# A change to a kernel

A Trainium2 kernel in raw Bass. Each change is traced through the code before it is run; then its result is given, and at the end why.

## The inputs

From the reference program:

~~~python
D_MODEL = 1024
BATCH = 1
SEQ = 2048
DEPTH = 1
D_MIX = D_MODEL
DN_WIDTH = D_MIX // 2
DN_HEADS = 4
DN_HEAD_DIM = DN_WIDTH // DN_HEADS
DN_CONV = 4
DN_CHUNK = 64
CF_WIDTH = D_MIX - DN_WIDTH
CF_KERNEL = 31
IN_COLS = 4 * DN_WIDTH + 2 * DN_HEADS + 2 * CF_WIDTH
N_GROUPS = 8
EXPERTS_PER_GROUP = 8
N_EXPERTS = N_GROUPS * EXPERTS_PER_GROUP
TOP_K = 2
D_EXPERT = D_MODEL // 2
MOE_BLOCK = 128
EPS = 1e-6
N_MOD = 6
kernel_name = "hybrid_deltanet_conformer_hmoe_block"
F32 = jnp.float32
_drawn_inputs = setup_inputs
def setup_inputs(seed: int = 0) -> dict:
    key = jax.random.key(seed)
    ks = jax.random.split(key, 32)
    L, D = DEPTH, D_MODEL
    nrm = lambda k, shape, s: jax.random.normal(k, shape, F32) * s
    gain = lambda k, shape: 1.0 + 0.02 * jax.random.normal(k, shape, F32)
    dt = jnp.exp(jax.random.uniform(ks[7], (L, DN_HEADS), F32) * (math.log(0.1) - math.log(1e-3)) + math.log(1e-3))
    return {
        "x": nrm(ks[0], (BATCH, SEQ, D), 1.0),
        "c": nrm(ks[1], (BATCH, D), 1.0),
        "w_ada": nrm(ks[2], (L, D, N_MOD * D), 0.5 * D ** -0.5),
        "b_ada": nrm(ks[3], (L, N_MOD * D), 0.02),
        "norm_pre_mix": gain(ks[4], (L, D)),
        "norm_post_mix": gain(ks[5], (L, D)),
        "w_in": nrm(ks[6], (L, D, IN_COLS), D ** -0.5),
        "dn_conv_w": nrm(ks[8], (L, DN_CONV, 3 * DN_WIDTH), DN_CONV ** -0.5),
        "dn_a_log": jnp.log(jax.random.uniform(ks[9], (L, DN_HEADS), F32, 1.0, 16.0)),
        "dn_dt_bias": dt + jnp.log(-jnp.expm1(-dt)),
        "dn_norm_w": gain(ks[10], (L, DN_HEAD_DIM)),
        "cf_pw1_b": nrm(ks[11], (L, 2 * CF_WIDTH), 0.02),
        "cf_dw_w": nrm(ks[12], (L, CF_KERNEL, CF_WIDTH), CF_KERNEL ** -0.5),
        "cf_dw_b": nrm(ks[13], (L, CF_WIDTH), 0.02),
        "cf_ln_w": gain(ks[14], (L, CF_WIDTH)),
        "cf_ln_b": nrm(ks[15], (L, CF_WIDTH), 0.02),
        "w_out": nrm(ks[16], (L, D_MIX, D), D_MIX ** -0.5),
        "norm_pre_ffn": gain(ks[17], (L, D)),
        "norm_post_ffn": gain(ks[18], (L, D)),
        "w_router_group": nrm(ks[19], (L, D, N_GROUPS), D ** -0.5),
        "b_router_group": nrm(ks[20], (L, N_GROUPS), 0.01),
        "w_router_expert": nrm(ks[21], (L, D, N_EXPERTS), D ** -0.5),
        "b_router_expert": nrm(ks[22], (L, N_EXPERTS), 0.01),
        "w_gate": nrm(ks[23], (L, N_EXPERTS, D, D_EXPERT), D ** -0.5),
        "w_up": nrm(ks[24], (L, N_EXPERTS, D, D_EXPERT), D ** -0.5),
        "w_down": nrm(ks[25], (L, N_EXPERTS, D_EXPERT, D), D_EXPERT ** -0.5),
    }
def setup_inputs(seed=0):
    import zlib
    import numpy as np
    out = dict(_drawn_inputs(seed))
    spreads = {}
    factors = {'cf_ln_b': 2.693, 'norm_post_ffn': 8.0, 'b_router_expert': 2.887}
    for name, (base, spread) in spreads.items():
        noise = np.random.default_rng([zlib.crc32(name.encode()), seed]).standard_normal(out[name].shape)
        drawn = base * np.exp(spread * noise) if base else spread * noise
        out[name] = __import__('jax').numpy.asarray(drawn.astype(out[name].dtype))
    for name, factor in factors.items():
        out[name] = (out[name] * factor).astype(out[name].dtype)
    return out
~~~

## The kernel

This version passes the check below. Parts that the changes do not touch are left out, as marked.

~~~python
from contextlib import ExitStack
import numpy as np
import concourse.bass as bass
from concourse import mybir
from concourse.alu_op_type import AluOpType as ALU
P = 128
SEQ, D = 2048, 1024
NCH = SEQ // P
KD = D // P
HEADS, HD = 4, 128
DNW = HEADS * HD
CFW = D - DNW
# ... lines 13 to 18 left out
NG, EPG = 8, 8
NE = NG * EPG
NR = NG + NE
DE = 512
KE = DE // P
EPS = 1e-6
# ... lines 25 to 34 stand in the diff
AXX = mybir.AxisListType.X
CH_C, CH_NPRE, CH_NFFN = 0, KD, 2 * KD
CH_DNW = 3 * KD
CH_CFB = CH_DNW + QKVG * DNT
# ... lines 39 to 42 left out
C_ID, C_UI, C_US, C_LS, C_ONE, C_LV = 0, 1, 2, 3, 4, 5
C_MATS = 5 + LEVELS
R_ADA, R_NPM, R_NPF = 0, 6 * D, 7 * D
R_DNN = 8 * D
# ... lines 47 to 52 left out
def build_setup(nc, ctx, t, dram):
    with ExitStack() as own:
        def sb(name, shape, dt=F32):
            return own.enter_context(nc.sbuf_tensor(name, shape, dt))
        def sem(name):
            return t.ctx.enter_context(nc.semaphore(name))
        mod = sb("mod", [P, 6 * D])
# ... lines 60 to 62 left out
        g2 = sb("g2", [P, D])
        cols = sb("modcols", [P, 4, KD])
        pa = [own.enter_context(nc.psum_tensor(f"ada_ps{s}", [P, 512], F32)) for s in range(2)]
        pt = [own.enter_context(nc.psum_tensor(f"modT_ps{s}", [P, KD, P], F32)) for s in range(2)]
        params_in, rows_in, w_in_loaded = sem("params_in"), sem("rows_in"), sem("w_in_loaded")
        wa_in = [sem("wa_in0"), sem("wa_in1")]
        c_silu, c_spread, ada_ps, ada_added = sem("c_silu"), sem("c_spread"), sem("ada_ps"), sem("ada_added")
        modT_ps, modT_read, tail, decay_exp = sem("modT_ps"), sem("modT_read"), sem("setup_tail"), sem("decay_exp")
        g2_out = sem("g2_out")
        NA = 6 * D // 512
        COLS = (0, 1, 3, 4)
        block = own.enter_context(nc.Block())
        @block.sync
        def _(sp):
            sp.dma_start(t.chp[:], dram["chp"]).then_inc(params_in, 16)
            sp.dma_start(t.cst[:], dram["cst"]).then_inc(params_in, 16)
# ... lines 79 to 87 left out
        def _(act):
# ... lines 89 to 92 left out
            act.dma_start(mod[:], row(R_ADA, 6 * D)).then_inc(rows_in, 16)
            act.dma_start(t.G1[:], row(R_NPM, D)).then_inc(rows_in, 16)
            act.dma_start(g2[:], row(R_NPF, D)).then_inc(rows_in, 16)
# ... lines 96 to 107 left out
        def _(pe):
# ... lines 109 to 117 left out
            for q, m in enumerate(COLS):
                if q >= 2:
                    pe.wait_ge(modT_read, q - 1)
                for k in range(KD):
                    part = mod[:, m * D:(m + 1) * D]
                    part = part[:, k * P:(k + 1) * P] if m < 3 else part.rearrange("p (q k) -> p k q", k=KD)[:, k, :]
                    mm = pe.transpose(pt[q % 2][:, k, :], part, t.cst[:, C_ID, :])
                mm.then_inc(modT_ps, 1)
        @block.vector
        def _(dve):
# ... lines 128 to 135 left out
            dve.scalar_tensor_tensor(t.G1[:], t.G1[:], ROOT_D, mod[:, 2 * D:3 * D], ALU.mult, ALU.mult).then_inc(tail, 1)
            dve.scalar_tensor_tensor(g2[:], g2[:], ROOT_D, mod[:, 5 * D:6 * D], ALU.mult, ALU.mult).then_inc(tail, 1)
# ... lines 138 to 148 left out
            dve.tensor_scalar(t.dnn[:], t.dnn[:], float(HD) ** 0.5, None, ALU.mult)
# ... lines 150 to 152 left out
def build_mixer(nc, t, dram):
    sems = []
    with ExitStack() as own:
        def sb(name, shape, dt=F32):
            return own.enter_context(nc.sbuf_tensor(name, shape, dt))
        def sem(name):
            sems.append(nc.alloc_semaphore(name))
            return sems[-1]
        xin = sb("xin", [P, D])
        junk = sb("junk", [P, D], BF16)
        hT = sb("hT", [P, KD, P])
# ... lines 164 to 171 left out
        h2n = sb("h2n", [P, D])
# ... lines 173 to 179 left out
        T, N, Pm, S = (sb(n, [P, HEADS, P]) for n in ("T", "N", "Pm", "S"))
# ... lines 181 to 196 left out
        def ps(name, shape):
            return own.enter_context(nc.psum_tensor(name, shape, F32))
# ... lines 199 to 205 left out
        (x_loaded, x_ss, x_var, x_rstd, xn_ready, xnT_ps, hT_ready) = map(sem, (
            "x_loaded", "x_ss", "x_var", "x_rstd", "xn_ready", "xnT_ps", "hT_ready"))
        (cfa_ps, cfb_ps, q_ps, k_ps, v_ps, z_ps, ba_ps) = map(sem, (
            "cfa_ps", "cfb_ps", "q_ps", "k_ps", "v_ps", "z_ps", "ba_ps"))
        (cfa_evac, cfb_evac, q_evac, k_evac, v_evac, z_evac) = map(sem, (
            "cfa_evac", "cfb_evac", "q_evac", "k_evac", "v_evac", "z_evac"))
        halo_dn, halo_cf, glu_done, cf_tap, dn_tap, z_ready = map(sem, (
            "halo_dn", "halo_cf", "glu_done", "cf_tap", "dn_tap", "z_ready"))
        (ba_biased, ba_neg, ba_exp, ba_ln, beta_den, softplus, g_ready, gU_ready, dec_ps, gates_ps,
         dec_exp, gates_exp, EU_ready, nbe_ready) = map(sem, (
            "ba_biased", "ba_neg", "ba_exp", "ba_ln", "beta_den", "softplus", "g_ready", "gU_ready",
            "dec_ps", "gates_ps", "dec_exp", "gates_exp", "EU_ready", "nbe_ready"))
        (qkv_act, qk_sq, kv_ps, ssq_ps, ssn_ready, rqk_ready, khat_ready, bv_ready, kw_ready, kdec_ready,
         khatT_ps, khatT_ready, kk_ps, attn_ps, KT_ready, attnT_ready) = map(sem, (
# ... lines 220 to 222 left out
        mask_done, p1_ps, p_ready, tp_ps, t_ready, pn_ps, n_ready = map(sem, (
            "mask_done", "p1_ps", "p_ready", "tp_ps", "t_ready", "pn_ps", "n_ready"))
        (wT_ps, nwT_ready, oS_ps, vn_ps, vn_ready, oa_ps, dS_ps, S_decayed, S_ready, o_step, o_ss, o_rs,
         o_gated, oT_ps, oT_ready) = map(sem, (
            "wT_ps", "nwT_ready", "oS_ps", "vn_ps", "vn_ready", "oa_ps", "dS_ps", "S_decayed", "S_ready",
            "o_step", "o_ss", "o_rs", "o_gated", "oT_ps", "oT_ready"))
        (mean_ps, xc_ready, xc_sq, var_ps, lnr_var, lnr_ready, lnd_ready, lnr_ps, cfn_ready, cf_ready) = map(sem, (
            "mean_ps", "xc_ready", "xc_sq", "var_ps", "lnr_var", "lnr_ready", "lnd_ready", "lnr_ps", "cfn_ready",
            "cf_ready"))
        (xr_loaded, mix_ps, mix_ss, mix_var, mix_rstd, mix_normed, x1_ready, x1_ss, x1_var, x1_rstd,
         h2n_ready, x1_out, h2n_out, h2T_ps, h2T_ready, lg_ps, lg_ready, lg_out, pstep, consts_set) = map(sem, (
# ... lines 234 to 275 left out
        def _(pe):
# ... lines 277 to 308 left out
            def decays(j):
                pe.wait_ge(gU_ready, j + 1)
                pe.wait_ge(oT_ready, j)
                pe.matmul(b7[:], t.cst[:, C_LS, :], gU[:], start=True, stop=True).then_inc(dec_ps, 1)
                pe.matmul(m_gate[:, 0:4], t.cst[:, C_UI, :], g4, start=True, stop=True)
                pe.matmul(m_gate[:, 4:8], t.cst[:, C_LS, :], g4, start=True, stop=True)
                pe.matmul(m_gate[:, 8:12], t.cst[:, C_ONE, :], g4, start=True, stop=True).then_inc(gates_ps, 1)
# ... lines 316 to 340 left out
            def ln_spread(i):
                pe.wait_ge(lnd_ready, i + 1)
                pe.matmul(m_lnr, t.cst[:, C_ONE, :], lnd, start=True, stop=True).then_inc(lnr_ps, 1)
# ... lines 344 to 623 left out
        def _(pool):
            def rsqrt_row(src, mid, dst, after, var, done, j):
                pool.wait_ge(after, j + 1)
                pool.tensor_tensor(mid, src, eps_d, ALU.add).then_inc(var, 1)
                pool.wait_ge(var, j + 1)
                pool.tensor_tensor(dst, mid, hp[:, 0:1], ALU.pow).then_inc(done, 1)
# ... lines 630 to 641 left out
            def front_EU(j):
                pool.wait_ge(dec_exp, j + 1)
                pool.tensor_tensor(EU[:], EU[:], over_heads(t.cst[:, C_UI, :], HEADS), ALU.mult).then_inc(EU_ready, 1)
# ... lines 645 to 727 left out
        def _(dve):
# ... lines 729 to 857 left out
            def output(i):
# ... lines 859 to 872 left out
                dve.tensor_reduce(oss, o2[:], AXX, ALU.add).then_inc(o_ss, 1)
            def gate(i):
# ... lines 875 to 895 left out
            o2_ready, o_scaled = sem("o2_ready"), sem("o_scaled")
            def turn(i, before, front, ahead):
# ... lines 898 to 901 left out
                if before:
# ... lines 903 to 907 left out
                if before:
# ... lines 909 to 911 left out
                for l in range(LEVELS):
# ... lines 913 to 924 left out
                    if l == 3 and before:
# ... lines 926 to 928 left out
                if ahead:
# ... lines 930 to 936 left out
                gate(i)
# ... lines 938 to 958 left out
            with dve.Fori(1, NCH - 2) as i:
                turn(i, True, True, True)
            turn(NCH - 2, True, True, False)
            turn(NCH - 1, True, False, False)
            post(NCH - 1)
            h2(NCH - 1)
# ... lines 965 to 980 stand in the diff
            return own.enter_context(nc.sbuf_tensor(name, shape, dt))
        def sem(name):
            return t.ctx.enter_context(nc.semaphore(name))
        lg = sb("lg_all", [P, NCH, NR])
        ids0 = sb("ids0", [P, NCH, 2], I32)
        io8 = sb("io8", [P, 2, NG])
        iop = sb("iop", [P, 1])
        gm, gs, m1, m2, ix, ew, dk = (sb(n, [P, NCH]) for n in ("gm", "gs", "m1", "m2", "ix", "ew", "dk"))
        ge, eq, ohg, sel, oh1, oh2, sel2 = (sb(n, [P, NCH, NG]) for n in ("ge", "eq", "ohg", "sel", "oh1", "oh2", "sel2"))
        M1, M2, MM, CC, V = (sb(n, [P, NCH, NG, EPG]) for n in ("M1", "M2", "MM", "CC", "V"))
        tot, keyrow, cmp_, perm, base_of, diag, base = (
            sb(n, [P, NE]) for n in ("tot", "keyrow", "cmp", "perm", "base_of", "base_diag", "base"))
# ... lines 993 to 999 stand in the diff
        rk = own.enter_context(nc.psum_tensor("rank_ps", [P, NCH * NE], F32))
        ip = own.enter_context(nc.psum_tensor("info_ps", [P, 512], F32))
        cb = own.enter_context(nc.psum_tensor("count_ps", [P, 512], F32))
        cn, ccol, nbr, basr = cb[:, 0:NE], cb[0:NE, NE:NE + 1], cb[:, 2 * NE:3 * NE], cb[:, 3 * NE:4 * NE]
        loaded, step, shifted, gexp, need_e2, e2, m_ready, rank_ps, perm_ready, order_ps, diag_ready, base_ps = map(
            sem, ("route_in", "route_step", "group_shifted", "group_exp", "gap_ready", "gap_exp", "choices_ready",
# ... lines 1006 to 1011 stand in the diff
            sp.dma_start(lg[:], dram["lg"].rearrange("t p e -> p t e")).then_inc(loaded, 16)
            sp.dma_start(ids0[:], dram["ids"]).then_inc(loaded, 16)
            sp.dma_start(io8[:], dram["io8"]).then_inc(loaded, 16)
            sp.dma_start(iop[:], dram["iop"]).then_inc(loaded, 16)
# ... lines 1016 to 1027 stand in the diff
            pool.wait_ge(filled, 16)
            pool.wait_ge(dest_ready, 2)
            for n in range(NCH):
                for k in range(2):
                    pool.indirect_dma_start(
                        out=dram["table"], out_offset=bass.IndirectOffsetOnAxis(ap=dest[:, n, k:k + 1], axis=0),
                        in_=ids0[:, n, k:k + 1].bitcast(U32), in_offset=None).then_inc(scattered, 16)
            pool.wait_ge(scattered, 16 * 2 * NCH)
        @block.scalar
        def _(act):
            act.wait_ge(shifted, 1)
# ... lines 1039 to 1044 stand in the diff
            mmv = MM[:].rearrange("p t g e -> p (t g e)")
            ccv = CC[:].rearrange("p t g e -> p (t g e)")
            pe.matmul(cn, t.cst[:, C_ONE, :], tot[:], start=True, stop=True)
            pe.matmul(ccol, tot[:], t.cst[:, C_ONE, 0:1], start=True, stop=True).then_inc(rank_ps, 1)
            for half in range(2):
                c = slice(half * 512, half * 512 + 512)
                pe.matmul(rk[:, c], t.cst[:, C_US, :], mmv[:, c], start=True, stop=False)
                mm = pe.matmul(rk[:, c], t.cst[:, C_ONE, :], ccv[:, c], start=False, stop=True)
            mm.then_inc(rank_ps, 1)
# ... lines 1054 to 1059 stand in the diff
        def _(dve):
            count = [0]
            def then(ins):
                count[0] += 1
                ins.then_inc(step, 1)
                dve.wait_ge(step, count[0])
            def onehot(values, top, out):
                then(dve.tensor_tensor(eq[:], values, over_cols(top, NG), ALU.is_equal))
                then(dve.scalar_tensor_tensor(eq[:], eq[:], -64.0, over_heads(io8[:, 1, :], NCH), ALU.mult, ALU.add))
                then(dve.tensor_reduce(ix[:], eq[:], AXX, ALU.min))
# ... lines 1070 to 1073 left out
            then(dve.tensor_reduce(gm[:], G, AXX, ALU.max))
# ... lines 1075 to 1078 left out
            then(dve.tensor_reduce(sel[:], V[:].rearrange("p t g e -> p t e g"), AXX, ALU.add))
            then(dve.tensor_reduce(m1[:], sel[:], AXX, ALU.max))
            onehot(sel[:], m1[:], oh1[:])
            then(dve.scalar_tensor_tensor(sel2[:], oh1[:], -1e30, sel[:], ALU.mult, ALU.add))
            then(dve.tensor_reduce(m2[:], sel2[:], AXX, ALU.max))
# ... lines 1084 to 1094 left out
            then(dve.scalar_tensor_tensor(keyrow[:], cn, float(NE), rkc[:, 0:NE], ALU.mult, ALU.add))
            then(dve.scalar_tensor_tensor(keycol[0:NE, :], ccol, float(NE), rkc[0:NE, 2 * NE:], ALU.mult, ALU.add))
            then(dve.tensor_scalar(nbi[0:NE, :], ccol, float(HB - 1), None, ALU.add))
            then(dve.tensor_scalar(nbi[0:NE, :], nbi[0:NE, :], 6, None, ALU.logical_shift_right))
# ... lines 1099 to 1121 stand in the diff
            v3 = V[:].rearrange("p t g e -> p t (g e)")
            then(dve.tensor_tensor(v3, rk[:].rearrange("p (t e) -> p t e", t=NCH), over_heads(base[:], NCH), ALU.add))
            for k, M in enumerate((M1, M2)):
                then(dve.tensor_tensor(M[:], M[:], V[:], ALU.mult))
                then(dve.tensor_reduce(dk[:], M[:].rearrange("p t g e -> p t (g e)"), AXX, ALU.add))
                then(dve.tensor_copy(di[:], dk[:]))
                then(dve.tensor_scalar(rowi[:], di[:], HB - 1, None, ALU.bitwise_and))
                then(dve.tensor_scalar(stepi[:], di[:], SIDE - 1, None, ALU.bitwise_and))
                then(dve.tensor_scalar(stepi[:], stepi[:], 6, None, ALU.logical_shift_right))
                then(dve.tensor_scalar(di[:], di[:], 13, None, ALU.logical_shift_right))
                then(dve.scalar_tensor_tensor(rowi[:], di[:], float(HB), rowi[:], ALU.mult, ALU.add))
                dve.scalar_tensor_tensor(dest[:, :, k], rowi[:], float(STEPS + 2), stepi[:], ALU.mult,
                                         ALU.add).then_inc(dest_ready, 1)
                dve.wait_ge(dest_ready, k + 1)
            dve.wait_ge(gexp, 1)
            then(dve.tensor_reduce(gs[:], ge[:], AXX, ALU.add))
            dve.wait_ge(e2, 1)
# ... lines 1139 to 1145 stand in the diff
            dve.wait_ge(ready, 1)
def build_experts(nc, r, t, dram):
    with ExitStack() as own:
        def sb(name, shape, dt=F32):
# ... lines 1150 to 1156 stand in the diff
        gcol, scol = sb("gather_rows", [P, 1], U32), sb("scatter_rows", [P, 1], U32)
        gate, up = (own.enter_context(nc.psum_tensor(n, [P, DE], F32)) for n in ("gate_ps", "up_ps"))
        xp = [own.enter_context(nc.psum_tensor(f"xT{n}_ps", [P, 4, P], F32)) for n in range(2)]
        hp = own.enter_context(nc.psum_tensor("hidT_ps", [P, KE, P], F32))
        yp = [own.enter_context(nc.psum_tensor(f"y{n}_ps", [P, 512], F32)) for n in range(2)]
        (cleared, gcol_set, scol_set, x_in, y_out, xT_ps, xT_ready, gate_done, up_done, silu_done, hid_ready,
         hidT_done, hidT_ready, y0_done, y1_done, y0_ready, y1_ready) = map(sem, (
            "xg_cleared", "gather_rows_set", "scatter_rows_set", "x_in", "y_out", "xT_done", "xT_ready", "gate_done",
            "up_done", "silu_done", "hid_ready", "hidT_done", "hidT_ready", "y0_done", "y1_done", "y0_ready",
            "y1_ready"))
# ... lines 1167 to 1210 stand in the diff
            def gather(s):
                pool.wait_ge(x_in, 16 * s)
                pool.wait_ge(xT_ps, 2 * s)
                pool.tensor_copy(gcol[:], r.tok[:, bass.ds(s, 1)]).then_inc(gcol_set, 1)
                pool.wait_ge(gcol_set, s + 1)
                pool.wait_ge(cleared, 1)
                pool.indirect_dma_start(out=xg[:], out_offset=None, in_=dram["h2"],
                                        in_offset=bass.IndirectOffsetOnAxis(ap=gcol[:], axis=0),
                                        bounds_check=s + (SEQ - 1), oob_is_err=False).then_inc(x_in, 16)
            def scatter(s):
                pool.wait_ge(y_out, 16 * s)
                pool.tensor_copy(scol[:], r.ids[:, bass.ds(s, 1)]).then_inc(scol_set, 1)
# ... lines 1223 to 1226 left out
                pool.indirect_dma_start(out=dram["y"], out_offset=bass.IndirectOffsetOnAxis(ap=scol[:], axis=0),
                                        in_=y[:], in_offset=None,
                                        bounds_check=s + (2 * SEQ - 1), oob_is_err=False).then_inc(y_out, 16)
# ... lines 1230 to 1232 left out
            with pool.Fori(0, steps) as s:
# ... lines 1234 to 1238 left out
        def _(pe):
            def x_transposes(s, half):
                if half == 0:
# ... lines 1242 to 1244 left out
                for k in range(4 * half, 4 * half + 4):
                    mm = pe.transpose(xp[half][:, k % 4, :], xv[:, k, :], ident)
                mm.then_inc(xT_ps, 1)
            def gate_up(s, u, m):
                out, before, done = ((gate, silu_done, gate_done), (up, hid_ready, up_done))[m]
                if m == 0:
# ... lines 1251 to 1258 stand in the diff
                pe.wait_ge(hid_ready, s + 1)
                pe.wait_ge(hidT_ready, s)
                hv = hs[:].rearrange("p (q k) -> p k q", k=KE)
                for k in range(KE):
                    mm = pe.transpose(hp[:, k, :], hv[:, k, :], ident)
                mm.then_inc(hidT_done, 1)
            def down(s, u, half):
# ... lines 1266 to 1293 stand in the diff
        def _(act):
            steps = steps_of(act)
            def x_evac(s):
                act.wait_ge(xT_ps, 2 * (s + 1))
                act.wait_ge(up_done, s)
                for k in range(KD):
                    ins = act.activation(xT[:, k, :], xp[k // 4][:, k % 4, :], ACT.Identity,
                                         bias=t.B2[:, k:k + 1], scale=t.A2[:, k:k + 1])
                ins.then_inc(xT_ready, 1)
            def silu(s):
                act.wait_ge(gate_done, s + 1)
                act.wait_ge(hidT_done, s)
                act.activation(hs[:], gate[:], ACT.Silu).then_inc(silu_done, 1)
            def hid_evac(s):
                act.wait_ge(hidT_done, s + 1)
                act.wait_ge(y1_done, s)
                act.copy(hT[:], hp[:]).then_inc(hidT_ready, 1)
            x_evac(0)
            with act.Fori(0, steps) as s:
# ... lines 1313 to 1316 left out
        def _(dve):
            steps = steps_of(dve)
            with dve.Fori(0, steps) as s:
                dve.wait_ge(up_done, s + 1)
                dve.wait_ge(silu_done, s + 1)
                dve.tensor_tensor(hs[:], hs[:], up[:], ALU.mult).then_inc(hid_ready, 1)
                for half in range(2):
                    dve.wait_ge(y_done[half], s + 1)
                    dve.wait_ge(y_out, 16 * s)
                    dve.tensor_copy(y[:, half * 512:(half + 1) * 512], yp[half][:]).then_inc(y_ready[half], 1)
def build_combine(nc, r, t, dram):
    with ExitStack() as own:
        TILES = 4
        def sb(name, shape, dt=F32):
            return own.enter_context(nc.sbuf_tensor(name, shape, dt))
        def sem(name):
            return t.ctx.enter_context(nc.semaphore(name))
        def four(make, name, *a):
            return [make(f"{name}{u}", *a) for u in range(TILES)]
        G2 = sb("G2", [P, D])
        yy, xx, oo = four(sb, "yy", [P, 2, D]), four(sb, "xx", [P, D]), four(sb, "oo", [P, D])
        junk = four(sb, "junk2_", [P, D], BF16)
        ss, var, rs = four(sb, "css", [P, 1]), four(sb, "cvar", [P, 1]), four(sb, "crs", [P, 1])
        hp = sb("half_pow2", [P, 2])
        g2_in, hp_set = sem("g2_in"), sem("half_pow_set")
        y_in, x_in, first, moe, ss_done, var_done, rs_done, scaled, added, stored = (four(sem, n) for n in (
# ... lines 1343 to 1347 left out
        block = own.enter_context(nc.Block())
        @block.sync
        def _(sp):
            sp.dma_start(G2[:], dram["g2"].to_broadcast([P, D])).then_inc(g2_in, 16)
            with sp.Fori(0, TURNS) as i:
                for u in range(TILES):
                    sp.wait_ge(moe[u], i)
                    sp.dma_start(yy[u][:], yd[bass.ds(TILES * i + u, 1)].rearrange("o p k d -> (o p) k d")).then_inc(y_in[u], 16)
                    sp.wait_ge(added[u], i)
                    sp.dma_start(xx[u][:], x1d[bass.ds(TILES * i + u, 1)].rearrange("o p d -> (o p) d")).then_inc(x_in[u], 16)
        @block.scalar
        def _(act):
            with act.Fori(0, TURNS) as i:
# ... lines 1361 to 1363 left out
                for u in range(TILES):
                    act.wait_ge(added[u], i + 1)
                    act.dma_start(od[bass.ds(TILES * i + u, 1)].rearrange("o p d -> (o p) d"), oo[u][:]).then_inc(stored[u], 16)
# ... lines 1367 to 1369 left out
        def _(pool):
            pool.memset(hp[:, 0:1], -0.5)
            pool.memset(hp[:, 1:2], D * EPS).then_inc(hp_set, 1)
            pool.wait_ge(hp_set, 1)
            with pool.Fori(0, TURNS) as i:
# ... lines 1375 to 1380 left out
        def _(dve):
            dve.wait_ge(g2_in, 16)
            with dve.Fori(0, TURNS) as i:
                for u in range(TILES):
                    w = r.wts[:, bass.ds(TILES * i + u, 1), :].rearrange("p o k -> p (o k)")
                    dve.wait_ge(y_in[u], 16 * (i + 1))
                    dve.wait_ge(stored[u], 16 * i)
                    dve.tensor_scalar(oo[u][:], yy[u][:, 0, :], w[:, 0:1], None, ALU.mult).then_inc(first[u], 1)
                    dve.wait_ge(first[u], i + 1)
# ... lines 1390 to 1399 left out
def build(nc, dram):
    with ExitStack() as ctx:
        def sb(where, name, shape, dt=F32):
            return where.enter_context(nc.sbuf_tensor(name, shape, dt))
        t, r = Tiles(), Tiles()
        t.ctx = ctx
        t.cst = sb(ctx, "cst", [P, C_MATS, P])
        t.A2, t.B2 = sb(ctx, "A2", [P, KD]), sb(ctx, "B2", [P, KD])
        with ExitStack() as mix:
            t.A1, t.B1 = sb(mix, "A1", [P, KD]), sb(mix, "B1", [P, KD])
            t.chp = sb(mix, "chp", [P, CH_COLS])
            t.G1 = sb(mix, "G1", [P, D])
            t.dnn = sb(mix, "dnn", [P, HD])
            t.gaterow, t.babias = sb(mix, "gaterow", [P, 2 * HEADS]), sb(mix, "babias", [P, 2 * HEADS])
            t.nega, t.halfb = sb(mix, "nega", [P, HEADS]), sb(mix, "halfb", [P, 2 * CFG])
            t.rbias = sb(mix, "rbias", [P, NR])
            t.wr = sb(mix, "wr", [P, KD, NR])
            t.win, t.wout = sb(mix, "win", [P, KD, IN_COLS]), sb(mix, "wout", [P, KD, D])
# ... lines 1418 to 1431 stand in the diff
    mats = [p == c, c >= p, c > p, c < p, np.ones((P, P))]
    mats += [(((p ^ c) >> n) == 1) & (c > p) for n in range(LEVELS)]
    cst = np.stack(mats, axis=1).astype(np.float32)
    pair = np.stack([np.arange(PAIRS // 2), PAIRS - 1 - np.arange(PAIRS // 2)], axis=1).reshape(-1)
    rank_at = (2 * pair[:, None] + np.arange(2)[None, :]).reshape(-1)
    rkc = np.concatenate([np.broadcast_to(NE - 1 - np.arange(NE), (P, NE)), np.broadcast_to(rank_at, (P, NE)),
                          NE - 1 - np.arange(P)[:, None]], axis=1).astype(np.float32)
    io8 = np.broadcast_to(np.stack([np.arange(8), np.arange(8) + 64]), (P, 2, 8)).astype(np.float32)
    iop = np.arange(P, dtype=np.float32)[:, None]
    tok = np.arange(NCH)[None, :] * P + np.arange(P)[:, None]
    ids = np.stack([2 * tok, 2 * tok + 1], axis=2).astype(np.int32)
    return {"cst": cst, "io8": io8, "iop": iop, "ids": ids, "rkc": rkc}
def kernel(**inputs):
# ... lines 1445 to 1459 left out
    feeds = {"x": a["x"][0], "chp": chp, "rows": rows, "w_ada": a["w_ada"][0], "w_in": cols(a["w_in"][0]),
             "w_out": cols(a["w_out"][0]), "w_r": w_r, "w_gate": a["w_gate"][0], "w_up": a["w_up"][0],
             "w_down": a["w_down"][0]}
    feeds.update(_constants())
    nc = _bacc.Bacc("TRN2", target_bir_lowering=False, num_devices=1, dynamic_dma_scratch_size=2048)
    arrays, dram = {}, {}
    for n, v in feeds.items():
        v = np.ascontiguousarray(v)
        arrays[f"in_{n}_dram"] = v
        dram[n] = nc.dram_tensor(f"in_{n}_dram", v.shape, mybir.dt.from_np(v.dtype), kind="ExternalInput").ap()
    for n, shape, dt in (("x1", (SEQ, D), F32), ("h2", (SEQ, D), F32), ("y", (2 * SEQ, D), F32),
                         ("lg", (NCH, P, NR), F32), ("g2", (1, D), F32), ("table", (P * (STEPS + 2), 1), U32)):
        dram[n] = nc.dram_tensor(f"{n}_dram", shape, dt, kind=SCRATCH).ap()
    dram["out"] = nc.dram_tensor("out_0_dram", (1, SEQ, D), F32, kind="ExternalOutput").ap()
# ... lines 1474 to 1476 left out
~~~

## The check

Each version is built for the chip and then run in the instruction-level simulator with its race detector on. The run must end, and the outputs must be finite and agree with the reference within bounds. A version can fail by a data race, a semaphore race, a deadlock, NaN or inf, wrong values, a read of memory that it has not written, or a refusal by the build. The simulator fills memory that was never written with NaN and refuses most reads of bytes that still belong to an earlier tile.

## Change 1, to the kernel above

~~~diff
--- before.py
+++ after.py
@@ -25,10 +25,12 @@
 ROOT_D = float(D) ** 0.5
 HB = P // 2
 PAIRS = NE // 2
+LONG = 20
 STEPS = 2 * SEQ // HB + PAIRS
+I_START, I_SHORT = LONG, 2 * LONG + 1
+I_COLS = I_SHORT + STEPS + 1
 SIDE = 1 << 13
 FREE_ROW = 1 << 14
-SLOTS = 4
 SCRATCH = "Internal"
 F32, BF16, I32, U32 = mybir.dt.float32, mybir.dt.bfloat16, mybir.dt.int32, mybir.dt.uint32
 ACT = mybir.ActivationFunctionType
@@ -965,16 +967,20 @@
             logits(NCH - 1)
     nc.clear_and_free_semaphores(sems)
     nc.all_engine_barrier()
-def load_gate_up(sp, r, dram, experts, u, landed):
-    for m, (w, done) in enumerate((("w_gate", r.gate_in), ("w_up", r.up_in))):
-        for side in range(2):
-            if m:
-                sp.wait_ge(r.gate_in[u][side], landed)
-            sp.dma_start(r.wgu[:, 2 * u + side, m * KD:(m + 1) * KD, :].rearrange("p k f -> p (k f)"),
-                         dram[w][bass.ds(experts[side], 1)].rearrange("o (p k) f -> p (o k f)", p=P)).then_inc(
-                             done[u][side], 16)
-def experts_of(sp, r, i, u):
-    return [sp.value_load(r.info[0:1, bass.ds(4 * i + 2 * u + side, 1)], min_val=0, max_val=NE - 1) for side in range(2)]
+MATS = ("w_gate", "w_up", "w_down")
+def weights_of(dram, m, expert):
+    w = dram[MATS[m]][bass.ds(expert, 1)]
+    return w.rearrange("o (p k) f -> p (o k f)", p=P)
+def load_long(sp, r, dram, m, expert, u):
+    dst = r.longdn[:, u] if m == 2 else r.longgu[:, u, m * KD:(m + 1) * KD, :]
+    sp.dma_start(dst.rearrange("p k f -> p (k f)"), weights_of(dram, m, expert)).then_inc(r.long_in[m][u], 16)
+def load_short(sp, r, dram, m, expert):
+    dst = r.shortdn[:] if m == 2 else r.shortgu[:, m * KD:(m + 1) * KD, :]
+    sp.dma_start(dst.rearrange("p k f -> p (k f)"), weights_of(dram, m, expert)).then_inc(r.short_in[m], 16)
+def long_expert(sp, r, a):
+    return sp.value_load(r.info[0:1, bass.ds(a, 1)], min_val=0, max_val=NE - 1)
+def short_expert(sp, r, s):
+    return sp.value_load(r.info[0:1, bass.ds(s + I_SHORT, 1)], min_val=0, max_val=NE - 1)
 def build_routing(nc, r, t, dram):
     with ExitStack() as own:
         def sb(name, shape, dt=F32):
@@ -993,7 +999,11 @@
         rkc = sb("rank_consts", [P, 2 * NE + 1])
         keycol, rankcol, nbcol, basecol = (sb(n, [P, 1]) for n in ("keycol", "rankcol", "nbcol", "basecol"))
         nbi = sb("nbi", [P, 1], I32)
-        starts = sb("starts", [P, PAIRS + 1])
+        rank_at, srow = sb("rank_at", [P, NE]), sb("step_row", [P, STEPS + 1])
+        nbs = sb("blocks_at", [P, NE])
+        starts, starts1 = sb("starts", [P, LONG + 1]), sb("starts1", [P, NE - LONG + 1])
+        vcol, vend = sb("first_step", [P, 1]), sb("end_step", [P, 1])
+        after, inside = sb("after_first", [P, STEPS + 1]), sb("inside", [P, STEPS + 1])
         di, rowi, stepi = (sb(n, [P, NCH], I32) for n in ("di", "rowi", "stepi"))
         dest = sb("dest", [P, NCH, 2], U32)
         fill = sb("fill", [P, STEPS + 2], U32)
@@ -1006,6 +1016,7 @@
                   "rank_ps", "perm_ready", "order_ps", "diag_ready", "base_ps"))
         filled, dest_ready, scattered, table_in = map(sem, ("filled", "dest_ready", "scattered", "table_in"))
         fill_set, info_ready, ready = sem("fill_set"), sem("info_ready"), sem("route_ready")
+        inside_ready, short_ps = sem("inside_ready"), sem("short_ps")
         block = own.enter_context(nc.Block())
         @block.sync
         def _(sp):
@@ -1016,12 +1027,13 @@
             sp.dma_start(rkc[:], dram["rkc"]).then_inc(loaded, 16)
             sp.wait_ge(fill_set, 1)
             sp.dma_start(dram["table"].rearrange("(p b) o -> p (b o)", p=P), fill[:]).then_inc(filled, 16)
-            sp.wait_ge(info_ready, 2)
-            for u in range(2):
-                load_gate_up(sp, r, dram, experts_of(sp, r, 0, u), u, 16)
-            sp.wait_ge(scattered, 16 * 2 * NCH)
-            sp.dma_start(r.ids[:], dram["table"].rearrange("(p b) o -> p (b o)", p=P)).then_inc(table_in, 16)
-            sp.wait_ge(table_in, 16)
+            sp.wait_ge(info_ready, 3)
+            first, second, short = long_expert(sp, r, 0), long_expert(sp, r, 1), short_expert(sp, r, 0)
+            for m in range(3):
+                load_long(sp, r, dram, m, first, 0)
+                load_short(sp, r, dram, m, short)
+            for m in range(3):
+                load_long(sp, r, dram, m, second, 1)
         @block.gpsimd
         def _(pool):
             pool.memset(fill[:], FREE_ROW).then_inc(fill_set, 1)
@@ -1039,6 +1051,9 @@
             act.activation(ge[:], ge[:], ACT.Exp).then_inc(gexp, 1)
             act.wait_ge(need_e2, 1)
             act.activation(ew[:], ew[:], ACT.Exp).then_inc(e2, 1)
+            act.wait_ge(scattered, 16 * 2 * NCH)
+            act.dma_start(r.ids[:], dram["table"].rearrange("(p b) o -> p (b o)", p=P)).then_inc(table_in, 16)
+            act.wait_ge(table_in, 16)
         @block.tensor
         def _(pe):
             pe.wait_ge(m_ready, 1)
@@ -1054,6 +1069,8 @@
             pe.wait_ge(perm_ready, 1)
             pe.matmul(nbr, nbcol[0:NE, :].to_broadcast([NE, P]), perm[0:NE, :], start=True, stop=True)
             pe.matmul(ip[0:1, 0:NE], iop[0:NE, :], perm[0:NE, :], start=True, stop=True).then_inc(order_ps, 1)
+            pe.wait_ge(inside_ready, 1)
+            pe.matmul(ip[0:1, NE:NE + STEPS + 1], iop[0:NE, :], inside[0:NE, :], start=True, stop=True).then_inc(short_ps, 1)
             pe.wait_ge(diag_ready, 1)
             pe.matmul(basr, t.cst[0:NE, C_ONE, :], diag[0:NE, :], start=True, stop=True).then_inc(base_ps, 1)
         @block.vector
@@ -1099,23 +1116,40 @@
             then(dve.tensor_copy(nbcol[0:NE, :], nbi[0:NE, :]))
             then(dve.tensor_scalar(cmp_[0:NE, :], keyrow[0:NE, :], keycol[0:NE, :], None, ALU.is_gt))
             then(dve.tensor_reduce(rankcol[0:NE, :], cmp_[0:NE, :], AXX, ALU.add))
+            ra = rank_at[:, 0:LONG].rearrange("p (i t) -> p i t", t=2)
+            H = LONG // 2
+            then(dve.tensor_scalar(rank_at[:, LONG:], rkc[:, LONG:NE], -1.0, float(NE - 1), ALU.mult, ALU.add))
+            then(dve.tensor_scalar(ra[:, :, 0], rkc[:, 0:H], -1.0, float(NE - 1), ALU.mult, ALU.add))
+            then(dve.tensor_scalar(ra[:, :, 1], rkc[:, 0:H], float(LONG - NE), None, ALU.add))
             then(dve.memset(starts[:, 0:1], 0.0))
-            dve.tensor_scalar(perm[0:NE, :], rkc[0:NE, NE:2 * NE], rankcol[0:NE, :], None,
+            then(dve.memset(starts1[:, 0:1], 0.0))
+            then(dve.memset(srow[:, 0:1], 0.0))
+            then(dve.tensor_tensor_scan(srow[:, 1:], t.cst[:, C_ONE, 0:STEPS], t.cst[:, C_ONE, 0:STEPS], 0.0, ALU.mult, ALU.add))
+            dve.tensor_scalar(perm[0:NE, :], rank_at[0:NE, :], rankcol[0:NE, :], None,
                               ALU.is_equal).then_inc(perm_ready, 1)
             dve.wait_ge(order_ps, 1)
             dve.wait_ge(perm_ready, 1)
-            then(dve.tensor_tensor_scan(starts[:, 1:], t.cst[:, C_ONE, 0:PAIRS], nbr.rearrange("p (r s) -> p s r", s=2)[:, 0, :],
-                                        0.0, ALU.mult, ALU.add))
-            dve.tensor_copy(r.info[0:1, 0:NE], ip[0:1, 0:NE]).then_inc(info_ready, 1)
-            dve.tensor_copy(r.info[0:1, NE:], starts[0:1, :]).then_inc(info_ready, 1)
-            bo = base_of[0:NE, :].rearrange("p (r s) -> p r s", s=2)
-            for side in range(2):
-                then(dve.tensor_scalar(bo[:, :, side], starts[0:NE, 0:PAIRS], float(HB), float(side * SIDE), ALU.mult,
-                                       ALU.add))
-            then(dve.tensor_tensor(base_of[0:NE, :], base_of[0:NE, :], perm[0:NE, :], ALU.mult))
-            then(dve.tensor_reduce(basecol[0:NE, :], base_of[0:NE, :], AXX, ALU.add))
+            then(dve.tensor_scalar(nbs[:, 0:LONG], nbr[:, 0:LONG], 1.0, None, ALU.max))
+            then(dve.tensor_copy(nbs[:, LONG:], nbr[:, LONG:]))
+            then(dve.tensor_tensor_scan(starts[:, 1:], t.cst[:, C_ONE, 0:LONG], nbs[:, 0:LONG], 0.0, ALU.mult, ALU.add))
+            then(dve.tensor_tensor_scan(starts1[:, 1:], t.cst[:, C_ONE, 0:NE - LONG], nbs[:, LONG:], 0.0, ALU.mult, ALU.add))
+            bo = base_of[0:NE, :]
+            then(dve.tensor_scalar(bo[:, 0:LONG], starts[0:NE, 0:LONG], float(HB), None, ALU.mult))
+            then(dve.tensor_scalar(bo[:, LONG:], starts1[0:NE, 0:NE - LONG], float(HB), float(SIDE), ALU.mult, ALU.add))
+            then(dve.tensor_tensor(bo, bo, perm[0:NE, :], ALU.mult))
+            then(dve.tensor_reduce(basecol[0:NE, :], bo, AXX, ALU.add))
+            then(dve.tensor_scalar(vcol[0:NE, :], basecol[0:NE, :], 1.0 / HB, float(-SIDE // HB), ALU.mult, ALU.add))
+            then(dve.tensor_tensor(vend[0:NE, :], vcol[0:NE, :], nbcol[0:NE, :], ALU.add))
+            then(dve.tensor_scalar(after[0:NE, :], srow[0:NE, :], vcol[0:NE, :], None, ALU.is_ge))
+            dve.scalar_tensor_tensor(inside[0:NE, :], srow[0:NE, :], vend[0:NE, :], after[0:NE, :], ALU.is_lt,
+                                     ALU.mult).then_inc(inside_ready, 1)
+            dve.tensor_copy(r.info[0:1, 0:LONG], ip[0:1, 0:LONG]).then_inc(info_ready, 1)
+            then(dve.tensor_tensor(starts[:, LONG:], starts[:, LONG:], starts1[:, NE - LONG:], ALU.max))
+            dve.tensor_copy(r.info[0:1, I_START:I_SHORT], starts[0:1, :]).then_inc(info_ready, 1)
             dve.tensor_scalar(diag[0:NE, :], t.cst[0:NE, C_ID, 0:NE], basecol[0:NE, :], None,
                               ALU.mult).then_inc(diag_ready, 1)
+            dve.wait_ge(short_ps, 1)
+            dve.tensor_copy(r.info[0:1, I_SHORT:], ip[0:1, NE:NE + STEPS + 1]).then_inc(info_ready, 1)
             dve.wait_ge(base_ps, 1)
             then(dve.tensor_copy(base[:], basr))
             dve.wait_ge(rank_ps, 2)
@@ -1139,7 +1173,7 @@
             then(dve.scalar_tensor_tensor(gs[:], ew[:], 1.0, gs[:], ALU.add, ALU.mult))
             then(dve.reciprocal(r.wts[:, :, 0], gs[:]))
             then(dve.tensor_tensor(r.wts[:, :, 1], r.wts[:, :, 0], ew[:], ALU.mult))
-            dve.wait_ge(info_ready, 2)
+            dve.wait_ge(info_ready, 3)
             dve.wait_ge(table_in, 16)
             dve.tensor_scalar(r.tok[:].bitcast(I32), r.ids[:].bitcast(I32), 1, None,
                               ALU.logical_shift_right).then_inc(ready, 1)
@@ -1150,7 +1184,6 @@
             return own.enter_context(nc.sbuf_tensor(name, shape, dt))
         def sem(name):
             return t.ctx.enter_context(nc.semaphore(name))
-        wdn = sb("wdn", [P, SLOTS, KE, D])
         xg, xT = sb("xg", [P, D]), sb("xT", [P, KD, P])
         hs, hT = sb("hid", [P, DE]), sb("hidT", [P, KE, P])
         y = sb("y", [P, D])
@@ -1167,44 +1200,40 @@
         y_done, y_ready = (y0_done, y1_done), (y0_ready, y1_ready)
         ident = t.cst[:, C_ID, :]
         sides = (slice(0, HB), slice(HB, P))
-        def start_of(eng, pair):
-            return eng.value_load(r.info[0:1, bass.ds(pair + NE, 1)], min_val=0, max_val=STEPS)
+        def start_of(eng, a):
+            return eng.value_load(r.info[0:1, bass.ds(a + I_START, 1)], min_val=0, max_val=STEPS)
         def steps_of(eng):
-            return eng.value_load(r.info[0:1, NE + PAIRS:NE + PAIRS + 1], min_val=2 * SEQ // P, max_val=STEPS)
+            return eng.value_load(r.info[0:1, I_START + LONG:I_START + LONG + 1], min_val=LONG, max_val=STEPS)
         block = own.enter_context(nc.Block())
         @block.sync
         def _(sp):
-            def load(i, u):
-                experts = experts_of(sp, r, i, u)
-                first = isinstance(i, int)
-                landed = 16
-                if not first:
-                    end = start_of(sp, 2 * i + u - 1)
-                    sp.reg_mul(counts[0], i, 16)
-                    sp.reg_add(counts[1], counts[0], 16)
-                    before, landed = (sp.snap(x) for x in counts)
-                    for side in range(2):
-                        sp.wait_ge(r.dn_in[1 - u][side], landed if u else before)
-                        sp.wait_ge(r.gate_in[u][side], before)
-                        sp.wait_ge(r.up_in[u][side], before)
-                    sp.wait_ge(up_done, end)
-                    load_gate_up(sp, r, dram, experts, u, landed)
-                    sp.wait_ge(y1_done, end)
-                for side in range(2):
-                    sp.wait_ge(r.up_in[u][side], landed)
-                    sp.dma_start(wdn[:, 2 * u + side].rearrange("p k d -> p (k d)"),
-                                 dram["w_down"][bass.ds(experts[side], 1)].rearrange(
-                                     "o (p k) d -> p (o k d)", p=P)).then_inc(r.dn_in[u][side], 16)
-            counts = [sp.alloc_register(n) for n in ("landed_before", "landed")]
-            load(0, 0)
-            load(0, 1)
-            with sp.Fori(1, PAIRS // 2) as i:
-                load(i, 0)
-                load(i, 1)
+            freed = (gate_done, up_done, y1_done)
+            def steps_but_last(first, end):
+                with sp.Fori(first, end - 1) as s:
+                    short = short_expert(sp, r, s + 1)
+                    for m in range(3):
+                        sp.wait_ge(freed[m], s + 1)
+                        load_short(sp, r, dram, m, short)
+            def expert_steps(i, u, ahead, follows):
+                first, end = start_of(sp, 2 * i + u), start_of(sp, 2 * i + u + 1)
+                steps_but_last(first, end)
+                if follows:
+                    short = short_expert(sp, r, end)
+                    if ahead:
+                        long = long_expert(sp, r, 2 * i + u + 2)
+                    for m in range(3):
+                        sp.wait_ge(freed[m], end)
+                        load_short(sp, r, dram, m, short)
+                        if ahead:
+                            load_long(sp, r, dram, m, long, u)
+            with sp.Fori(0, LONG // 2 - 1) as i:
+                expert_steps(i, 0, True, True)
+                expert_steps(i, 1, True, True)
+            expert_steps(LONG // 2 - 1, 0, False, True)
+            expert_steps(LONG // 2 - 1, 1, False, False)
             for u in range(2):
-                for side in range(2):
-                    for weights_in in (r.gate_in, r.up_in, r.dn_in):
-                        sp.wait_ge(weights_in[u][side], 16 * (PAIRS // 2))
+                for m in range(3):
+                    sp.wait_ge(r.long_in[m][u], 16 * (LONG // 2))
         @block.gpsimd
         def _(pool):
             steps = steps_of(pool)
@@ -1251,8 +1280,8 @@
                     pe.wait_ge(xT_ready, s + 1)
                 pe.wait_ge(before, s)
                 for k in range(KD):
-                    for side in range(2):
-                        mm = pe.matmul(out[sides[side], :], xT[:, k, sides[side]], r.wgu[:, 2 * u + side, m * KD + k, :],
+                    for side, w in enumerate((r.longgu[:, u], r.shortgu[:])):
+                        mm = pe.matmul(out[sides[side], :], xT[:, k, sides[side]], w[:, m * KD + k, :],
                                        start=(k == 0), stop=(k == KD - 1))
                 mm.then_inc(done, 1)
             def hid_transposes(s):
@@ -1266,28 +1295,27 @@
                 pe.wait_ge(hidT_ready, s + 1)
                 pe.wait_ge(y_ready[half], s)
                 for k in range(KE):
-                    for side in range(2):
-                        mm = pe.matmul(yp[half][sides[side], :], hT[:, k, sides[side]],
-                                       wdn[:, 2 * u + side, k, half * 512:(half + 1) * 512],
+                    for side, w in enumerate((r.longdn[:, u], r.shortdn[:])):
+                        mm = pe.matmul(yp[half][sides[side], :], hT[:, k, sides[side]], w[:, k, half * 512:(half + 1) * 512],
                                        start=(k == 0), stop=(k == KE - 1))
                 mm.then_inc(y_done[half], 1)
             x_transposes(0, 0)
             x_transposes(0, 1)
-            with pe.Fori(0, PAIRS // 2) as i:
+            def landed(m, i, u, s):
+                pe.wait_ge(r.long_in[m][u], 16 * (i + 1))
+                pe.wait_ge(r.short_in[m], 16 * (s + 1))
+            with pe.Fori(0, LONG // 2) as i:
                 for u in range(2):
                     first, end = start_of(pe, 2 * i + u), start_of(pe, 2 * i + u + 1)
                     with pe.Fori(first, end) as s:
-                        pe.wait_ge(r.gate_in[u][0], 16 * (i + 1))
-                        pe.wait_ge(r.gate_in[u][1], 16 * (i + 1))
+                        landed(0, i, u, s)
                         gate_up(s, u, 0)
-                        pe.wait_ge(r.up_in[u][0], 16 * (i + 1))
-                        pe.wait_ge(r.up_in[u][1], 16 * (i + 1))
+                        landed(1, i, u, s)
                         gate_up(s, u, 1)
                         x_transposes(s + 1, 0)
                         hid_transposes(s)
                         x_transposes(s + 1, 1)
-                        pe.wait_ge(r.dn_in[u][0], 16 * (i + 1))
-                        pe.wait_ge(r.dn_in[u][1], 16 * (i + 1))
+                        landed(2, i, u, s)
                         down(s, u, 0)
                         down(s, u, 1)
         @block.scalar
@@ -1418,14 +1446,15 @@
             build_setup(nc, mix, t, dram)
             build_mixer(nc, t, dram)
         r.ids, r.tok = sb(ctx, "ids", [P, STEPS + 2], U32), sb(ctx, "tok", [P, STEPS + 2], U32)
-        r.info = sb(ctx, "info", [1, NE + PAIRS + 1], I32)
+        r.info = sb(ctx, "info", [1, I_COLS], I32)
         r.wts = sb(ctx, "wts", [P, NCH, 2])
-        r.wgu = sb(ctx, "wgu", [P, SLOTS, 2 * KD, DE])
-        r.gate_in, r.up_in, r.dn_in = (
-            [[ctx.enter_context(nc.semaphore(f"{n}{u}{side}")) for side in range(2)] for u in range(2)]
-            for n in ("gate_in", "up_in", "down_in"))
-        build_routing(nc, r, t, dram)
-        build_experts(nc, r, t, dram)
+        r.long_in = [[ctx.enter_context(nc.semaphore(f"long_{n}{u}")) for u in range(2)] for n in ("gate", "up", "down")]
+        r.short_in = [ctx.enter_context(nc.semaphore(f"short_{n}")) for n in ("gate", "up", "down")]
+        with ExitStack() as wts:
+            r.longgu, r.longdn = sb(wts, "longgu", [P, 2, 2 * KD, DE]), sb(wts, "longdn", [P, 2, KE, D])
+            r.shortgu, r.shortdn = sb(wts, "shortgu", [P, 2 * KD, DE]), sb(wts, "shortdn", [P, KE, D])
+            build_routing(nc, r, t, dram)
+            build_experts(nc, r, t, dram)
         build_combine(nc, r, t, dram)
 def _constants():
     p, c = np.arange(P)[:, None], np.arange(P)[None, :]
~~~

### Trace

1. The diff in order.
- Constants: LONG=20, STEPS=4096/64+32=96, I_START=20, I_SHORT=41, I_COLS=138; SLOTS goes.
- New loaders use `long_in[m][u]` and `short_in[m]`.
- Routing tiles added: `rank_at`, `srow`, `nbs`, `starts1`, `vcol`, `vend`, `after`, `inside`. Semaphores added: `inside_ready`, `short_ps`.
- SP waits `info_ready` 3 and issues nine weight loads. The table load moves to ACT.
- PE adds a matmul into `ip[0:1, 64:161]`.
- DVE computes the new order, starts and short-step row.
- Experts: `wdn` goes; the sync loop and the PE operands change.
- `build`: weight tiles sit in their own stack around routing and experts.

2. Space. The weights take 64+32+32+16 = 144 KiB. Routing's own tiles are about 34 KiB (five [16,8,8] tiles are 20 KiB), experts' about 16 KiB. The peak in routing and experts stays near 185 KiB with `cst`, far below the limit. Combine now runs after these tiles are released: does a DMA still write them? PE has waited for `short_in[m]` 16*(s+1) at its last step, and SP waits for `long_in[m][u]` at 160 before the block ends. Closed.

3. `rank_at`. `rkc[j]`=63-j. Even places: -(63-j)+63 = j, 0..9. Odd places: 63-j-44 = 19-j, 19..10. From 20 on: j. Each rank appears once. Every write goes through `then`, so `perm` reads finished data, and `perm_ready` follows.

4. Scans. `srow[:,1:]` computes state*1+1, giving 1..96, from 96 of the 128 columns of C_ONE. `starts` has 21 columns, `starts1` 45; each column 0 is memset. `nbs` is the block count, at least 1 for the long places. Every tile is written before its read.

5. Destinations. A long base is start*64, a short one 8192+start*64; 95*64=6080 stays under 8192, so the `SIDE - 1` mask and the shift by 13 separate them. For a short expert `vcol` = basecol/64-128 = its start; for a long one it is at least 32 below zero, so `srow < vend` is false. `inside` marks exactly the steps of each short expert. Steps past the last short block give expert 0, a legal index. Does the total fit 96 steps? That depends on the counts; 64 full blocks split over two sides, with partial ones, make an overflow improbable.

6. Info row. `ip` columns 64..160 fit the 512 of the bank. The copies fill 0:20, 20:41 (21 columns) and 41:138 (97 columns). Three increments of `info_ready`, all from DVE, meet the waits for 3.

7. PSUM use of `ip`, engine by engine. PE: `matmul(ip[0:1, 0:NE]...)` increments `order_ps`; next `pe.wait_ge(inside_ready, 1)` and `matmul(ip[0:1, NE:NE + STEPS + 1]...)`. DVE: the operation writing `inside` carries `.then_inc(inside_ready, 1)`, and the next DVE instruction is `dve.tensor_copy(r.info[0:1, 0:LONG], ip[0:1, 0:LONG])`. Is that read ordered before the new matmul? `order_ps` orders the old write before the read only. `inside_ready` fires at the completion of the instruction in front of the copy, so PE is released exactly when the copy may start. Nothing waited on by PE follows the copy: `diag_ready` is awaited after the new matmul. Both touch partition 0 of the one bank `info_ps`. The columns differ (0:20 and 64:161), yet the Trainium skill's PSUM page says guards must go by bank and quadrant, not address, and that a TensorE write with a VectorE read there at once raises PSUM_COLLISION even at disjoint columns. The pair is unordered, with starts close in time.

8. Does `start=True` of the second matmul hurt columns 0:20? It clears the written-bits of the bank, not the data; the group in 0:64 has stopped. Values stay right.

9. Other banks. `cb`: DVE's last read of `nbr` is the `nbs` copy, finished through `then` before `diag_ready`, hence before PE writes `basr`. During the last info copy PE may write `basr`, but that is `cb`, not `ip`; `short_ps` orders the new matmul before that read. `rk` lies elsewhere.

10. ACT. `act.wait_ge(scattered, 512)` follows the `e2` activation. Pool's scatters need `dest_ready`, which DVE raises before it waits for `gexp` and `e2`; DVE waits `table_in` only at the end. No cycle is visible.

11. Sync loop. Say place 0 has steps 0..2. `steps_but_last(0,3)` loads short data for steps 1 and 2, after `freed[m]` 1 and 2. At the end, `freed[m]` >= 3, then short 3 and long expert 2 into u=0. PE at step 3 needs `short_in` 64 and `long_in[m][1]` 16, the latter loaded by routing. Middle, i=5: u's next load is the seventh, wanted at i=6 as 112. Last place, 19: loads up to end-1, no load beyond. Each `long_in` reaches 10*16. One-step places need zero inner trips; the code of `Fori` is not printed. `freed` proves the previous DMA had landed, because PE waited for it, so, one-step places apart, two DMAs never share a semaphore in flight.

12. Overwrites. Gate columns are reused after `gate_done`, up after `up_done`, down after `y1_done`, which ends both halves. Each expert place has at least one step, so PE has awaited each long load. `starts[:, LONG:]` takes the maximum with the short total, so surplus short steps run under place 19.

13. Weighing. Arithmetic and counts hold, and so does the weight pipeline, but for the one-step places that step 11 leaves open. The one fault found is step 7: a PE write and a DVE read of bank `info_ps`, quadrant 0, with no wait between them. The doubt is whether the checker objects to disjoint columns of one bank. Forecast: a PSUM bank conflict reported in routing.

Verdict before the run: it fails with a data race (chance of passing: 36 in 100).

### Result

The version failed with a data race.

~~~text
PsumBankConflict: PSUM bank conflict (core 0): PE WRITE(info_ps) and the earlier DVE READ(info_ps) both use PSUM bank 2, partitions 0-31, and nothing orders them: the earlier instruction is DVE instruction #3664 and engine PE is only synchronized with DVE instructions through #3663.
Prior Instruction I-4792 : DVE TensorCopy out=[dt.int32@info_set:[[138, 1], [1, 20]]] in=[dt.float32@info_ps_set:[[512, 1], [1, 20]]]  update:S[info_ready]++1
Current Instruction I-4654 :  PE Matmult wait:S[inside_ready]>=1 out=[dt.float32@info_ps_set+64:[[512, 1], [1, 97]]] in=[dt.float32@inside_set:[[97, 64], [1, 97]], dt.float32@iop_set:[[1, 64], [1, 1]]] start_tensor_calc=True stop_tensor_calc=True tile_size=(64, 32) tile_position=(0, 0)  update:S[short_ps]++1
~~~

## Trying a fix

Step 7 found this. DVE instruction #3664 is the copy of 20 columns of `info_ps`, I-4792; PE's write of 97 columns at offset 64, I-4654, waits only on `inside_ready`, which covers DVE through #3663. The copy has to move before that signal and be awaited.

~~~diff
--- before.py
+++ after.py
@@ -1130,4 +1130,6 @@
             dve.wait_ge(order_ps, 1)
             dve.wait_ge(perm_ready, 1)
+            dve.tensor_copy(r.info[0:1, 0:LONG], ip[0:1, 0:LONG]).then_inc(info_ready, 1)
+            dve.wait_ge(info_ready, 1)
             then(dve.tensor_scalar(nbs[:, 0:LONG], nbr[:, 0:LONG], 1.0, None, ALU.max))
             then(dve.tensor_copy(nbs[:, LONG:], nbr[:, LONG:]))
@@ -1144,5 +1146,4 @@
             dve.scalar_tensor_tensor(inside[0:NE, :], srow[0:NE, :], vend[0:NE, :], after[0:NE, :], ALU.is_lt,
                                      ALU.mult).then_inc(inside_ready, 1)
-            dve.tensor_copy(r.info[0:1, 0:LONG], ip[0:1, 0:LONG]).then_inc(info_ready, 1)
             then(dve.tensor_tensor(starts[:, LONG:], starts[:, LONG:], starts1[:, NE - LONG:], ALU.max))
             dve.tensor_copy(r.info[0:1, I_START:I_SHORT], starts[0:1, :]).then_inc(info_ready, 1)
~~~

After `order_ps` the copy reads finished columns, and DVE waits for it before it can issue the instruction that raises `inside_ready`, so PE's write follows the read. `info_ready` still receives three increments; the other two come after the new wait, so it brings no semaphore race. No tile is added. The remaining risk is a fault in the expert loops or step counts that the routing report hid, though steps 11 and 12 hold but for the one-step places left open. Chance of passing: 85 in 100.

The patched version passed the check.

The run confirms that the routing conflict is gone, and the check found no second fault behind it; the version was not run on a chip. The patch cures the fault and keeps the whole change and its three `info_ready` increments. Its cost is one more wait: DVE waits for the copy before it starts the `nbs` and `starts` work. The copy did not have to move, as was said before the run: PE could instead wait, before the new matmul, for an increment that the copy itself raises.

## Why change 1 failed

In the passing kernel before the change, no matmul into `ip` followed the copy, so `order_ps` was enough.

The rule stands in the message and in the Trainium skill's PSUM page: engines are kept apart by bank and quadrant, not by address. On a chip the error is therefore to be expected, and the copy may read wrong data, whenever the two overlap; this kernel was not run there.

The trace in hindsight. The forecast was right, and step 7 reached it by the true cause. The result settles the doubt of step 13, since the checker does object to disjoint columns.

Step 5 is false in "That depends on the counts" and "an overflow improbable". Ranks descend by count, so the 20 long places take at most 64+20=84 blocks. The 44 short ones hold at most 2816 of 4096 rows, hence at most 44+44=88. Both stay under 96 for any counts.

Step 11 left the zero-trip behaviour of `Fori` open; the patched version keeps that loop and passed, though no run shows that a zero-trip case occurred.

To carry over. When a change adds an access to a PSUM bank and quadrant that another engine also reads or writes, check that one of the two accesses starts only after the other is complete, even if the columns differ. An increment raised by the instruction in front of the earlier access does not show that this access is complete.
